# A change to a kernel

A Trainium2 kernel in raw Bass. Each change is traced through the code before it is run; then its result is given, and at the end why.

## The inputs

From the reference program:

~~~python
D_MODEL = 2048
BATCH = 1
SEQ = 512
DEPTH = 1
HEAD_DIM = 128
GDN_HEADS = 8
GDN_WIDTH = GDN_HEADS * HEAD_DIM
GDN_CONV = 4
GDN_CHUNK = 64
MOBA_HEADS = 8
MOBA_WIDTH = MOBA_HEADS * HEAD_DIM
MOBA_BLOCK = 256
MOBA_TOPK = 3
MOBA_QCHUNK = 32
ROPE_THETA = 10000.0
EPS = 1e-6
N_BRANCH = 2
SPLIT_SIZES = [3 * GDN_WIDTH, GDN_WIDTH, GDN_HEADS, GDN_HEADS,
               3 * MOBA_WIDTH, MOBA_WIDTH, N_BRANCH * D_MODEL]
SPLIT_POINTS = [int(s) for s in np.cumsum(SPLIT_SIZES)[:-1]]
IN_COLS = int(sum(SPLIT_SIZES))
kernel_name = "hybrid_gdn_moba_gated_merge"
_drawn_inputs = setup_inputs
def setup_inputs(seed: int = 0) -> dict:
    key = jax.random.key(seed)
    ks = jax.random.split(key, 14)
    f32 = jnp.float32
    x = jax.random.normal(ks[0], (BATCH, SEQ, D_MODEL), f32)
    norm_w = 1.0 + 0.02 * jax.random.normal(ks[1], (DEPTH, D_MODEL), f32)
    w_in = jax.random.normal(ks[2], (DEPTH, D_MODEL, IN_COLS), f32) * D_MODEL ** -0.5
    gdn_conv_w = jax.random.normal(ks[3], (DEPTH, GDN_CONV, 3 * GDN_WIDTH), f32) * GDN_CONV ** -0.5
    gdn_a_log = jnp.log(jax.random.uniform(ks[4], (DEPTH, GDN_HEADS), f32, 1.0, 16.0))
    dt = jnp.exp(jax.random.uniform(ks[5], (DEPTH, GDN_HEADS), f32, np.log(1e-3), np.log(1e-1)))
    gdn_dt_bias = dt + jnp.log(-jnp.expm1(-dt))
    gdn_norm_w = 1.0 + 0.02 * jax.random.normal(ks[6], (DEPTH, HEAD_DIM), f32)
    moba_q_norm_w = 1.0 + 0.02 * jax.random.normal(ks[7], (DEPTH, HEAD_DIM), f32)
    moba_k_norm_w = 1.0 + 0.02 * jax.random.normal(ks[8], (DEPTH, HEAD_DIM), f32)
    w_out_gdn = jax.random.normal(ks[9], (DEPTH, GDN_WIDTH, D_MODEL), f32) * GDN_WIDTH ** -0.5
    w_out_moba = jax.random.normal(ks[10], (DEPTH, MOBA_WIDTH, D_MODEL), f32) * MOBA_WIDTH ** -0.5
    w_o = jax.random.normal(ks[11], (DEPTH, D_MODEL, D_MODEL), f32) * D_MODEL ** -0.5
    return {"x": x, "norm_w": norm_w, "w_in": w_in, "gdn_conv_w": gdn_conv_w,
            "gdn_a_log": gdn_a_log, "gdn_dt_bias": gdn_dt_bias, "gdn_norm_w": gdn_norm_w,
            "moba_q_norm_w": moba_q_norm_w, "moba_k_norm_w": moba_k_norm_w,
            "w_out_gdn": w_out_gdn, "w_out_moba": w_out_moba, "w_o": w_o}
def setup_inputs(seed=0):
    import zlib
    import numpy as np
    out = dict(_drawn_inputs(seed))
    spreads = {}
    factors = {'norm_w': 5.157, 'gdn_norm_w': 8.0, 'moba_q_norm_w': 8.0, 'moba_k_norm_w': 8.0}
    for name, (base, spread) in spreads.items():
        noise = np.random.default_rng([zlib.crc32(name.encode()), seed]).standard_normal(out[name].shape)
        drawn = base * np.exp(spread * noise) if base else spread * noise
        out[name] = __import__('jax').numpy.asarray(drawn.astype(out[name].dtype))
    for name, factor in factors.items():
        out[name] = (out[name] * factor).astype(out[name].dtype)
    return out
~~~

## The kernel

This version passes the check below. Parts that the changes do not touch are left out, as marked.

~~~python
from contextlib import ExitStack
import numpy as np
import concourse.bass as bass
from concourse import mybir
F32 = mybir.dt.float32
F32R = mybir.dt.float32r
ALU = mybir.AluOpType
ACT = mybir.ActivationFunctionType
AX_X = mybir.AxisListType.X
P = 128
D = 2048
T = 512
NT = T // P
KT = D // P
H = 8
# ... lines 16 to 22 left out
COL_GATE = COL_MOBA + 4 * W
# ... lines 24 to 28 left out
NW = len(STRIPES)
N1 = NW * H
BA_G = 11
X_SPLIT = 3 * D // 4
HALF = T // 2
COLS = 512
UK = 2
UNIT = UK * COLS
RINGS = 4
SLOT_A, SLOT_B, SLOT_C = range(3)
NP = 7
P11, P12, PS1, PS2, PS4, PS3, P22 = range(NP)
# ... lines 41 to 43 left out
G_QUADS, Y_QUADS, W_QUADS = 4, 4, 2
Y0, YB, W0 = G_QUADS, G_QUADS + 2, G_QUADS + Y_QUADS
NQ = W0 + W_QUADS
BLOCK_E, BLOCK_ROW, BLOCK_COL = (0, 2, 1, 0), (0, 0, 1, 1), (0, 1, 1, 0)
BLOCK_PRODUCT = (P12, PS4, PS3, P22)
LEAD = RINGS
def ku(q):
    return 2 if Y0 <= q < W0 else 4
def unit(q, p=0, j=0):
    return sum(NP * ku(i) for i in range(q)) + p * ku(q) + j
def ended(q, p):
    return unit(q, p, ku(q) - 1) + 1
def formed(q, i, j):
    return sum(4 * ku(b) for b in range(q)) + i * ku(q) + j + 1
def op_loads(q, j, slot, nth):
    quads = sum(j < ku(b) for b in range(q))
    before = (1, N1 // RING, 1)[slot]
    return 16 * (before + (2, 1, 3)[slot] * quads + nth + 1)
def place(n):
    for q in range(NQ):
        if n < unit(q + 1):
            p, j = divmod(n - unit(q), ku(q))
            return q, p, j
# ... lines 67 to 76 stand in the diff
         unit(3, P22, 0): (OF_A, PS2), unit(4, P11, 0): (OF_A, PS4), unit(4, P11, 1): (OF_A, PS3),
         unit(4, P12, 1): (OF_A, P22),
         unit(4, PS4, 0): (OF_B, P11), unit(4, PS4, 1): (OF_B, P12), unit(4, PS3, 0): (OF_B, PS1),
# ... lines 80 to 87 left out
SEMS = """
# ... lines 89 to 97 left out
 vT_mm vb ks_mm vbk vn_mm vn st_mm st o_mm o_sq o_hi o_lo o_ss o_ln o_rn o_1 o_2 o_out
 zclamp zsig zs
 b_sq b_hi b_lo b_ss b_ln b_rn b_n b_cos b_sinlo b_sinhi b_rope bvT_mm bvT
# ... lines 101 to 107 stand in the diff
    xs = x[0]
    outs = out[0]
    w_in3 = w_in[0].rearrange("(k p) c -> p k c", p=P)
    wg3 = w_out_gdn[0].rearrange("(k p) c -> p k c", p=P)
    wm3 = w_out_moba[0].rearrange("(k p) c -> p k c", p=P)
# ... lines 113 to 118 stand in the diff
        def sb(name, shape, dt=F32, at=ctx):
            return at.enter_context(nc.sbuf_tensor(name, shape, dt))
# ... lines 121 to 130 left out
        h_hi32, h_hi = sb_both("h_hi", [P, KT, T], ctx)
        h_lo32, h_lo = sb_both("h_lo", [P, KT, T], ctx)
        late = ExitStack()
        ops = sb("operands", [P, 3, 4, UNIT], at=late)
# ... lines 135 to 137 left out
        late = ExitStack()
        E = [sb(f"e_block{i}", [P, 2, COLS], at=late) for i in range(3)]
        late.close()
        sg = sb("sg", [P, 2, 2, T])
# ... lines 142 to 144 left out
        lnscale = sb("lnscale", [P, 1])
        ones_f = sb("ones_f", [P, P])
# ... lines 147 to 152 stand in the diff
        ba = mgt[:, 0, :6 * NT * H].rearrange("p (b t h) -> p b t h", b=6, t=NT)
        alog, dtb = mgt[:, 1, 0:H], mgt[:, 1, H:2 * H]
        ssx, rsx = mgt[:, 1, 2 * H:2 * H + NT], mgt[:, 1, 2 * H + NT:2 * H + 2 * NT]
        late = ExitStack()
        ring_hi = sb("ring_hi", [P, RINGS, UNIT], F32R, at=late)
        ring_lo = sb("ring_lo", [P, RINGS, UNIT], F32R, at=late)
        S32, S = sb_both("sums", [P, 3, 2, 8, HALF], late)
# ... lines 160 to 227 left out
        def sums(i, which):
            return S[:, i, (which, 1 - which, which)[i]]
        def sums32(i):
            return S32[:, i, (1, 0, 1)[i]]
        def region(arr, kh, th):
            return arr[:, 8 * kh:8 * kh + 8, th * HALF:(th + 1) * HALF]
        hi, lo, sm = (h_hi, h_hi32), (h_lo, h_lo32), (S, S32)
        regions = (((hi, 0, 0), (lo, 0, 0), (hi, 1, 0), (lo, 1, 0), (hi, 0, 1), (lo, 0, 1), (lo, 1, 1)),
                   ((sm, 0, 0), (sm, 0, 1), (sm, 1, 0), (sm, 1, 1), (hi, 1, 1), (hi, 1, 0), (hi, 0, 1)))
        def branch_part(b, p, which, f32=False):
            both, i, j = regions[b][p]
            arr = both[1 if f32 else 0]
            full = arr[:, i, j] if both is sm else region(arr, i, j)
            return full[:, 4 * which:4 * which + 4, :]
        def stage(b):
# ... lines 243 to 253 stand in the diff
            kh, th = {P11: (0, 0), P12: (1, 0), PS3: (0, 1), P22: (1, 1)}[p]
            return region(h_hi, kh, th)[:, k, tok], region(h_lo, kh, th)[:, k, tok]
        def right(q, kb, cb, j):
            k = kb * UK * ku(q) + UK * j
            if q < Y0:
                src, c = w_in3, COL_GATE + 2 * COLS * q
            elif q < W0:
                src, c = (wg3, wm3)[(q - Y0) // 2], 2 * COLS * (q % 2)
            else:
                src, c = wo3, 2 * COLS * (q - W0)
# ... lines 264 to 273 left out
        op_loaded = ((s["x_loaded0"], s["x_loaded1"], s["x_loaded2"], s["x_loaded3"]),
# ... lines 275 to 278 left out
        x_res = (s["x_res0"], s["x_res1"], s["x_res2"])
# ... lines 280 to 283 left out
        def _(sp):
# ... lines 285 to 366 left out
            def load_gate(q, i):
# ... lines 368 to 375 left out
                if q >= YB:
# ... lines 377 to 379 left out
                    sp.dma_start(part_tile(b), m_dram[q - YB, i]).then_inc(gate_loaded[b % 2], 16)
            def load_x(q, i):
# ... lines 382 to 388 left out
                sp.dma_start(E[e][:], token_block(xs, q, i)).then_inc(x_res[e], 16)
            def quad_loads(q):
# ... lines 391 to 397 left out
                if q == Y0 - 1:
                    sp.wait_ge(s["pe_unit"], ended(q, PS1))
                    sp.wait_ge(s["o_out"], 16 * H)
                    sp.dma_start(stage(0), o_dram[0:H].rearrange("k p t -> p k t")).then_inc(s["stage_a"], 16)
# ... lines 402 to 412 left out
                if q == Y0 - 1:
                    sp.wait_ge(s["pe_unit"], ended(q, PS4))
                    sp.wait_ge(s["ob_out"], 16 * H)
                    sp.dma_start(stage(1), o_dram[H:].rearrange("k p t -> p k t")).then_inc(s["stage_b"], 16)
                if Y0 <= q < W0:
                    load_gate(q, 3)
                if q + 1 < NQ:
# ... lines 420 to 428 stand in the diff
        def _(pool):
# ... lines 430 to 442 left out
            def head(h, p):
# ... lines 444 to 449 stand in the diff
                        .then_inc(s["ob_out"], 16)
                pool.wait_ge(s["Ln"], h + 1)
# ... lines 452 to 457 stand in the diff
                    pool.wait_ge(s["s_mm"], 4 * h)
# ... lines 459 to 492 stand in the diff
                    pool.wait_ge(s["g_sig"], 3 * (4 * q + i) + 3)
                    pool.dma_start(g_dram[q, i], flat(E[e])).then_inc(e_stored[e], 16)
                elif q < YB:
                    pool.wait_ge(s["y_g"], 4 * (q - Y0) + i + 1)
                    pool.dma_start(m_dram[q - Y0, i], flat(E[e])).then_inc(e_stored[e], 16)
# ... lines 498 to 537 stand in the diff
        def _(pe):
            def products(slot, k0, k1):
# ... lines 540 to 547 left out
                if k1 == KT:
                    mm.then_inc(s["win_done"], 1)
            def products_half(slot, half):
                tok = slice(half * T // 2, (half + 1) * T // 2)
# ... lines 552 to 629 left out
            def ma(h, k):
                src = (xb, xa, xb)[k]
# ... lines 632 to 717 left out
            def head(h, p):
# ... lines 719 to 816 left out
            def beta_alpha(half):
                tok = slice(half * T // 2, (half + 1) * T // 2)
# ... lines 819 to 863 left out
            last = H - 1
# ... lines 865 to 895 left out
            def product_unit(q, p, j):
# ... lines 897 to 902 left out
                for t in range(2):
# ... lines 904 to 906 left out
                    for kk in range(UK):
                        k = UK * j + kk
                        c = slice(kk * COLS, (kk + 1) * COLS)
                        a_hi, a_lo = left(q, p, k, t)
# ... lines 911 to 953 left out
        def _(act):
# ... lines 955 to 1077 left out
            def head(h, p):
# ... lines 1079 to 1144 left out
            last = H - 1
# ... lines 1146 to 1196 left out
            def op_hi(n):
# ... lines 1198 to 1200 left out
                else:
                    act.wait_ge(s["pe_unit"], n - LEAD + 1)
                if p in (P11, P12, PS4):
                    act.wait_ge(op_loaded[SOURCE[p]][j], op_loads(q, j, SOURCE[p], (P11, P12, PS4).index(p) // 2))
                else:
                    act.wait_ge(s["t_formed"], formed(q, (PS1, PS2, PS3, P22).index(p), j))
                act.activation(ring_hi[:, n % RINGS, :], ops[:, SOURCE[p], j, :], ACT.Copy).then_inc(s["op_hi"], 1)
            head(last, last - 1)
            def copy_out(q, p):
                e = {P11: 0, PS1: 1, PS2: 2, PS3: 0}[p]
                act.wait_ge(s["pe_unit"], ended(q, p))
                if p == PS3:
                    if q < YB:
                        act.wait_ge(e_stored[0], stored(q, 0))
                    else:
                        act.wait_ge(s["yT_mm"], 4 * (q - YB) + 1)
                elif q > 0:
# ... lines 1218 to 1220 left out
                    else:
                        act.wait_ge(s["yT_mm"], 4 * (q - 1 - YB) + i + 1)
                for t in range(2):
                    act.activation(E[e][:, t, :], bank[2 * PAIR[p] + t][:], ACT.Copy).then_inc(s["e_copy"], 1)
# ... lines 1225 to 1228 left out
            def merged_copy(q, i):
                b = 4 * (q - YB) + i
                act.wait_ge(s["yT_mm"], b + 1)
                k = 8 * (q - YB) + 4 * BLOCK_COL[i]
                tok = slice(BLOCK_ROW[i] * HALF, (BLOCK_ROW[i] + 1) * HALF)
                for d in range(2):
# ... lines 1235 to 1280 stand in the diff
                else:
                    act.wait_ge(s["a_step"], STEP_AT[phase, p])
                    src = branch_part(b, p, 1, True)
                act.wait_ge(s["pe_unit"], PART_FREE[b][p])
                act.activation(branch_part(b, p, 0), src, ACT.Copy).then_inc(s["a_hi"], 1)
# ... lines 1286 to 1288 left out
            op_hi(2)
            zsig(last, 1)
            op_hi(3)
# ... lines 1292 to 1298 stand in the diff
            pTc(last, 1)
            op_hi(6)
# ... lines 1301 to 1306 stand in the diff
                            unit(W0, PS1, 2): PS2, unit(W0, PS2, 1): PS4, unit(W0, PS2, 3): PS3,
                            unit(W0, PS4, 1): P22}
            for n in range(8, N_UNITS):
                op_hi(n)
                for q in range(W0):
# ... lines 1312 to 1314 left out
                    for i in range(4):
                        if q < Y0 and n == ended(q, BLOCK_PRODUCT[i]) + LEAD + 1:
                            gate_sigmoid(q, i)
# ... lines 1318 to 1328 stand in the diff
                    merged_hi(merged_hi_at[n])
        @block.vector
        def _(dve):
# ... lines 1332 to 1338 left out
            def cgrow(h):
                dve.wait_ge(s["cgrow_mm"], h + 1)
                dve.wait_ge(s["cg_dts"], h)
                for t in range(NT):
                    dve.scalar_tensor_tensor(dT[:, tile4(t)], G2[:, tile4(t)], hcol[:, HC_CG, t:t + 1],
                                             plane(C_DMASK), ALU.subtract, ALU.add).then_inc(s["cg_arg"], 1)
# ... lines 1345 to 1363 left out
            def sq_lo(h, c):
                k = ("gk", "gq")[c]
                dve.wait_ge(s["sq_hi"], 2 * h + c + 1)
                dve.tensor_tensor(rawc_r[k][:, 4:], rawc[k][:, 4:], onorm_r[:].bitcast(F32), ALU.subtract).then_inc(s["sq_lo"], 1)
# ... lines 1368 to 1467 left out
            def b_norm(h, c):
                r, w = ((kr, R_KW), (qr, R_QW))[c]
                x_ = pt[:, c, :]
                lo, hi = slice(0, P // 2), slice(P // 2, P)
# ... lines 1472 to 1483 left out
                dve.tensor_tensor(r[:], r[:], pt[:, 3, :], ALU.add).then_inc(s["b_rope"], 1)
            def bvTs(h):
                dve.wait_ge(s["bvT_mm"], h + 1)
                dve.wait_ge(s["pv_mm"], h)
                dve.tensor_copy(vT[:], A2[:]).then_inc(s["bvT"], 1)
            def softmax_max(h, t):
                ps = (A0, A1)[t % 2]
                dve.wait_ge(s["s_mm"], 4 * h + t + 1)
# ... lines 1492 to 1504 left out
            def attn_out(h):
                dve.wait_ge(s["pv_mm"], h + 1)
                dve.wait_ge(s["zs"], 2 * h + 2)
                dve.tensor_tensor(pr1[:], A0[:], zB[:], ALU.mult).then_inc(s["ob"], 1)
            def head(h, p):
                n = h * NW
                if p is None:
# ... lines 1512 to 1519 left out
                    sq_lo(h, 0)
# ... lines 1521 to 1526 stand in the diff
                    zclamp(p, 1)
                    softmax_max(p, 1)
                    softmax_norm(p, 0)
# ... lines 1530 to 1535 stand in the diff
                    conv(h, 0)
                    split(n + 2, 2)
# ... lines 1538 to 1543 stand in the diff
                kT(h)
                silu(h, 1)
# ... lines 1546 to 1551 stand in the diff
                split(n + 4, 0)
# ... lines 1553 to 1560 stand in the diff
                ma(h, 0)
# ... lines 1562 to 1569 stand in the diff
                b_lo(h, 0)
# ... lines 1571 to 1587 left out
            last = H - 1
# ... lines 1589 to 1605 left out
            dve.tensor_tensor(w16s[:, :, 1, :], w16[:], w16s[:, :, 0, :].bitcast(F32), ALU.subtract).then_inc(s["w16_lo"], 1)
# ... lines 1607 to 1614 left out
            def decays():
# ... lines 1616 to 1620 left out
                dve.tensor_tensor(ab, ab, parts[:, :, 1, :], ALU.add).then_inc(s["hc_set"], 1)
# ... lines 1622 to 1631 left out
            def cumulated():
# ... lines 1633 to 1638 left out
                dve.tensor_tensor(ba[:, 3], ba[:, 2], ba[:, 1], ALU.subtract).then_inc(s["ba_step"], 1)
            def head_columns():
# ... lines 1641 to 1643 left out
                for kind, b in ((HC_G, 5), (HC_CG, 1), (HC_B, 0), (HC_KD, 3), (HC_GL, 2)):
                    dve.tensor_copy(hc[:, :, kind, :], ba[:, b].rearrange("p t h -> p h t")).then_inc(s["hc_set"], 1)
                for kind, b in ((HC_NB, 0), (HC_NBE, 4)):
# ... lines 1647 to 1652 stand in the diff
            def op_lo(n):
                q, p, j = place(n)
                dve.wait_ge(s["op_hi"], n + 1)
# ... lines 1656 to 1659 left out
                dve.tensor_tensor(ring_lo[:, n % RINGS, :], ops[:, SOURCE[p], j, :],
                                  ring_hi[:, n % RINGS, :].bitcast(F32), ALU.subtract).then_inc(s["op_lo"], 1)
            head(last, last - 1)
# ... lines 1663 to 1669 stand in the diff
            def block_add(q, i):
                e, p = BLOCK_E[i], BLOCK_PRODUCT[i]
                dve.wait_ge(s["pe_unit"], ended(q, p))
# ... lines 1673 to 1680 left out
                elif q < W0:
                    b = 4 * (q - Y0) + i
                    dve.wait_ge(gate_loaded[b % 2], 16 * (b // 2 + 1 + max(0, b // 2 - 3)))
                    dve.tensor_tensor(flat(E[e]), flat(E[e]), gate_tile(b), ALU.mult).then_inc(s["y_g"], 1)
# ... lines 1685 to 1726 stand in the diff
                if p == PS1:
                    a_step(n, dst, st21, st22, ALU.add)
                elif p == PS2:
# ... lines 1730 to 1734 left out
            def branch_lo(phase, p):
                b = phase - OF_A
                if p in (P11, P12, P22):
                    src = stage_part(b, *{P11: (0, 0), P12: (1, 0), P22: (1, 1)}[p])
                else:
# ... lines 1740 to 1785 stand in the diff
            op_lo(5)
            softmax_max(last, 3)
# ... lines 1788 to 1797 stand in the diff
                               unit(4, PS2, 0): (OF_B, PS1), unit(4, PS2, 1): (OF_B, PS2),
                               unit(4, PS4, 0): (OF_B, PS4), unit(5, PS4, 1): (OF_B, PS3)}
            branch_lo_at = {unit(3, PS3, 2): (OF_A, P11), unit(3, PS3, 3): (OF_A, P12), unit(3, P22, 0): (OF_A, PS1),
# ... lines 1801 to 1805 left out
            for n in range(8, N_UNITS):
                q, p, j = place(n)
                op_lo(n)
                for qb in range(NQ):
                    for pb in range(NP):
                        if n == ended(qb, pb) + LEAD - 1:
                            if qb >= W0 and pb in (P11, PS1, PS2, PS3):
# ... lines 1813 to 1829 stand in the diff
                    branch_lo(*branch_lo_at[n])
                if n == unit(W0 - 1, PS1, 0):
                    merged_lo(P11)
# ... lines 1833 to 1853 stand in the diff
                    merged_lo(PS3)
                elif n == unit(W0, PS4, 2):
# ... lines 1856 to 1886 left out
        args.append(nc.dram_tensor(name, a.shape, mybir.dt.from_np(a.dtype), kind="ExternalInput").ap())
# ... lines 1888 to 1891 left out
~~~

## The check

Each version is built for the chip and then run in the instruction-level simulator with its race detector on. The run must end, and the outputs must be finite and agree with the reference within bounds. A version can fail by a data race, a semaphore race, a deadlock, NaN or inf, wrong values, a read of memory that it has not written, or a refusal by the build. The simulator fills memory that was never written with NaN and refuses most reads of bytes that still belong to an earlier tile.

## Change 1, to the kernel above

~~~diff
--- before.py
+++ after.py
@@ -67,10 +67,9 @@
     return NQ, 0, n - unit(NQ)
 N_UNITS = unit(NQ)
 OWN, OF_A, OF_B, OF_MERGED = range(4)
-STEP_AT = {(OWN, PS1): 3, (OWN, PS2): 5, (OWN, PS4): 7,
-           (OF_A, PS1): 8, (OF_A, PS2): 9, (OF_A, PS4): 10, (OF_A, PS3): 11,
-           (OF_B, PS1): 12, (OF_B, PS2): 13, (OF_B, PS4): 14, (OF_B, PS3): 15,
-           (OF_MERGED, PS1): 17, (OF_MERGED, PS2): 19, (OF_MERGED, PS4): 21}
+STEP_AT = {(OF_A, PS1): 11, (OF_A, PS2): 12, (OF_A, PS4): 13, (OF_A, PS3): 14,
+           (OF_B, PS1): 15, (OF_B, PS2): 16, (OF_B, PS4): 17, (OF_B, PS3): 18,
+           (OF_MERGED, PS1): 20, (OF_MERGED, PS3): 21, (OF_MERGED, PS2): 22, (OF_MERGED, PS4): 23}
 PART_FREE = ((ended(3, P11), ended(3, P11), ended(3, P12), ended(3, P12), ended(3, PS3), ended(3, PS3), ended(3, P22)),
              (ended(3, PS1), ended(3, PS1), ended(3, PS2), ended(3, PS2), ended(3, P22), ended(5, PS1), ended(5, PS4)))
 HI_AT = {unit(3, PS3, 0): (OF_A, P11), unit(3, PS3, 1): (OF_A, P12), unit(3, PS3, 2): (OF_A, PS1),
@@ -101,7 +100,7 @@
  s_mm s_mask s_max s_nmax s_exp s_rec s_norm pT_mm pT pv_mm ob ob_out
  t_formed op_hi op_lo pe_unit e_copy c_add g_clamp g_sig y_g y_sum yT_mm mg_copy
  gate_loaded0 gate_loaded1 x_res0 x_res1 x_res2
- e_stored0 e_stored1 e_stored2 stage_a stage_b a_step a3_step a_hi a_lo
+ e_stored0 e_stored1 e_stored2 stage_a stage_b a_step own_stored a_hi a_lo
 """.split()
 def hybrid_layer(nc, x, norm_w, w_in, gdn_conv_w, gdn_a_log, gdn_dt_bias, gdn_norm_w, moba_q_norm_w,
                  moba_k_norm_w, w_out_gdn, w_out_moba, w_o, consts, rope, out):
@@ -113,6 +112,7 @@
     wo3 = w_o[0].rearrange("(k p) c -> p k c", p=P)
     o_dram = nc.dram_tensor("branch_outputs", (2 * H, P, T), F32, kind="Internal").ap()
     g_dram = nc.dram_tensor("gates", (G_QUADS, 4, P, 2 * COLS), F32, kind="Internal").ap()
+    own_dram = nc.dram_tensor("row_sums", (4, P, 8, HALF), F32, kind="Internal").ap()
     m_dram = nc.dram_tensor("branch_a", (2, 4, P, 2 * COLS), F32, kind="Internal").ap()
     ctx = ExitStack()
     with ctx:
@@ -147,6 +147,7 @@
         ones = sb("ones", [P, P], F32R)
         mean = sb("mean", [P, P], F32R)
         chan = sb("chan", [P, P])
+        own = sg[:].rearrange("p a b t -> p (a b t)").rearrange("p (k t) -> p k t", t=HALF)
         zB, zt = mgt[:, 0, :], mgt[:, 1, :]
         baT = sg[:4 * H, 0, 0, :]
         ab = mgt[:, 1, P:P + NT * 2 * H].rearrange("p (t c) -> p t c", t=NT)
@@ -243,11 +244,23 @@
             return S32[:, 2 * b].rearrange("p h k t -> p (h k t)").rearrange("p (k t) -> p k t", t=T)
         def stage_part(b, kh, th):
             return stage(b)[:, 4 * kh:4 * kh + 4, th * HALF:(th + 1) * HALF]
+        def merged_hi_plane(p):
+            return {P11: region(h_hi, 0, 0), P12: region(h_hi, 1, 0), PS1: S[:, 0, 0], PS2: S[:, 1, 0], PS4: S[:, 1, 1],
+                    PS3: region(h_hi, 0, 1), P22: region(h_hi, 1, 1)}[p]
+        def merged_lo_plane(p):
+            return {P11: S[:, 2, 0], P12: S[:, 2, 1], PS1: S[:, 0, 1], PS2: region(h_lo, 0, 0), PS4: region(h_lo, 1, 0),
+                    PS3: region(h_lo, 0, 1), P22: region(h_lo, 1, 1)}[p]
+        def merged_f32(p):
+            return {P11: region(h_lo32, 0, 0), P12: region(h_lo32, 1, 0), PS1: region(h_hi32, 1, 1),
+                    PS2: region(h_lo32, 0, 0), PS4: region(h_lo32, 1, 0), PS3: region(h_lo32, 0, 1),
+                    P22: region(h_lo32, 1, 1)}[p]
         def left(q, p, k, t):
             tok = slice(t * P, (t + 1) * P)
             if Y0 <= q < W0:
                 b = (q - Y0) // 2
                 return branch_part(b, p, 0)[:, k, tok], branch_part(b, p, 1)[:, k, tok]
+            if q >= W0:
+                return merged_hi_plane(p)[:, k, tok], merged_lo_plane(p)[:, k, tok]
             if p in (PS1, PS2, PS4):
                 i = (PS1, PS2, PS4).index(p)
                 return sums(i, 0)[:, k, tok], sums(i, 1)[:, k, tok]
@@ -420,9 +433,20 @@
                     load_third(q + 1)
                     if q + 1 == W0:
                         load_second(q + 1)
+            def load_own(i, dst, sem):
+                sp.wait_ge(s["own_stored"], 16 * 4)
+                sp.dma_start(dst, own_dram[i]).then_inc(sem, 16)
             load_first(0)
             load_third(0)
+            sp.wait_ge(s["o_out"], 16 * H)
+            load_own(0, sums32(0), s["stage_a"])
             load_second(0)
+            sp.wait_ge(s["s_mm"], 4 * H)
+            sp.wait_ge(s["b_rope"], 2 * H)
+            load_own(1, sums32(1), s["stage_b"])
+            load_own(2, sums32(2), x_res[1])
+            sp.wait_ge(s["win_done"], N1)
+            load_own(3, region(h_lo32, 0, 1), x_res[2])
             for q in range(NQ):
                 quad_loads(q)
         @block.gpsimd
@@ -444,6 +468,8 @@
                 pool.wait_ge(s["cg_dt"], h + 1)
                 pool.wait_ge(s["n3_mm"], h)
                 pool.tensor_tensor(q4(dTs), q4(dT), over(plane(C_STRICT)), ALU.mult).then_inc(s["cg_dts"], 1)
+                if h is last:
+                    store_own(0)
                 if p is not None:
                     pool.wait_ge(s["ob"], h)
                     pool.dma_start(o_dram[bass.ds(p + H, 1)].rearrange("o p t -> p (o t)"), pr1[:])\
@@ -452,6 +478,10 @@
                 pool.wait_ge(s["ma_mm"], 3 * h)
                 pool.tensor_tensor(q4(lm[1]), q4(Ln), over(plane(C_L32)), ALU.mult).then_inc(s["L32m"], 1)
                 pool.tensor_tensor(q4(lm[2]), q4(Ln), over(plane(C_L64)), ALU.mult).then_inc(s["L64m"], 1)
+                if h is last:
+                    store_own(1)
+                    store_own(2)
+                    store_own(3)
                 pool.wait_ge(s["rope_loaded"], 16)
                 for c, r in ((0, kr), (1, qr)):
                     pool.wait_ge(s["b_n"], 2 * h + c + 1)
@@ -459,34 +489,16 @@
                     pool.tensor_tensor(r[:], pt[:, c, :], cos, ALU.mult).then_inc(s["b_cos"], 1)
                 pool.wait_ge(s["o_2"], h + 1)
                 pool.dma_start(o_dram[bass.ds(h, 1)].rearrange("o p t -> p (o t)"), o1[:]).then_inc(s["o_out"], 16)
+            last = H - 1
+            def store_own(i):
+                pool.wait_ge(s["a_step"], (3, 5, 7, 10)[i])
+                pool.dma_start(own_dram[i], own).then_inc(s["own_stored"], 16)
             head(0, None)
-            with pool.Fori(1, H) as i:
+            with pool.Fori(1, H - 1) as i:
                 head(i, i - 1)
+            head(last, last - 1)
             pool.wait_ge(s["ob"], H)
             pool.dma_start(o_dram[2 * H - 1], pr1[:]).then_inc(s["ob_out"], 16)
-            def form_t1(q):
-                for j in range(ku(q)):
-                    pool.wait_ge(op_loaded[SLOT_A][j], op_loads(q, j, SLOT_A, 0))
-                    pool.wait_ge(op_loaded[SLOT_B][j], op_loads(q, j, SLOT_B, 0))
-                    pool.tensor_tensor(ops[:, SLOT_B, j, :], ops[:, SLOT_B, j, :], ops[:, SLOT_A, j, :], ALU.subtract)\
-                        .then_inc(s["t_formed"], 1)
-            def form_t2(q):
-                for j in range(ku(q)):
-                    pool.wait_ge(op_loaded[SLOT_C][j], op_loads(q, j, SLOT_C, 1))
-                    pool.wait_ge(s["op_lo"], unit(q, PS1, j) + 1)
-                    pool.tensor_tensor(ops[:, SLOT_B, j, :], ops[:, SLOT_C, j, :], ops[:, SLOT_B, j, :], ALU.subtract)\
-                        .then_inc(s["t_formed"], 1)
-            def form_t3(q):
-                for j in range(ku(q)):
-                    pool.wait_ge(op_loaded[SLOT_A][j], op_loads(q, j, SLOT_A, 1))
-                    pool.tensor_tensor(ops[:, SLOT_A, j, :], ops[:, SLOT_A, j, :], ops[:, SLOT_C, j, :], ALU.subtract)\
-                        .then_inc(s["t_formed"], 1)
-            def form_t4(q):
-                for j in range(ku(q)):
-                    pool.wait_ge(op_loaded[SLOT_C][j], op_loads(q, j, SLOT_C, 2))
-                    pool.wait_ge(s["t_formed"], formed(q, 1, j))
-                    pool.tensor_tensor(ops[:, SLOT_C, j, :], ops[:, SLOT_C, j, :], ops[:, SLOT_B, j, :], ALU.subtract)\
-                        .then_inc(s["t_formed"], 1)
             def store_block(q, i):
                 e = BLOCK_E[i]
                 if q < Y0:
@@ -498,40 +510,9 @@
                 elif q >= W0:
                     pool.wait_ge(s["c_add"], 2 * (4 * q + i) + 2)
                     pool.dma_start(token_block(outs, q, i), E[e][:]).then_inc(e_stored[e], 16)
-            a21, a21l, a21h = region(h_lo32, 0, 1), region(h_lo, 0, 1).bitcast(F32), region(h_hi, 0, 1).bitcast(F32)
-            a11h, a11l = region(h_hi, 0, 0).bitcast(F32), region(h_lo, 0, 0).bitcast(F32)
-            def own_s3():
-                pool.wait_ge(s["win_done"], N1)
-                pool.wait_ge(s["a_step"], 2)
-                pool.tensor_tensor(a21, a21l, a11l, ALU.subtract).then_inc(s["a3_step"], 1)
-                pool.wait_ge(s["a3_step"], 1)
-                pool.tensor_tensor(a21, a21, a21h, ALU.add).then_inc(s["a3_step"], 1)
-                pool.wait_ge(s["a3_step"], 2)
-                pool.tensor_tensor(a21, a21, a11h, ALU.subtract).then_inc(s["a3_step"], 1)
-            def merged_s3():
-                pool.wait_ge(s["a_step"], STEP_AT[OF_MERGED, PS1])
-                pool.wait_ge(s["a_lo"], 4 + 2 * NP + 1)
-                pool.tensor_tensor(a21, a21, a11h, ALU.subtract).then_inc(s["a3_step"], 1)
-                pool.wait_ge(s["a3_step"], 4)
-                pool.tensor_tensor(a21, a21, a11l, ALU.subtract).then_inc(s["a3_step"], 1)
-            form_t1(0)
-            own_s3()
             for q in range(NQ):
-                if q > 0:
-                    store_block(q - 1, 3)
-                form_t2(q)
-                if q == W0:
-                    merged_s3()
-                form_t3(q)
-                store_block(q, 0)
-                form_t4(q)
-                if q + 1 < NQ and q + 1 != W0:
-                    form_t1(q + 1)
-                store_block(q, 1)
-                store_block(q, 2)
-                if q + 1 == W0:
-                    form_t1(q + 1)
-            store_block(NQ - 1, 3)
+                for i in range(4):
+                    store_block(q, i)
             for e in range(3):
                 pool.wait_ge(e_stored[e], stored(NQ - 3, (3, 2, 1)[e]))
         @block.tensor
@@ -1235,46 +1216,34 @@
                     act.activation(h_lo32[:, k + 2 * d:k + 2 * d + 2, tok],
                                    bank[6 + d][:].rearrange("p (d t) -> p d t", d=2), ACT.Copy)\
                         .then_inc(s["mg_copy"], 1)
-            def sums_hi(phase, p):
-                i = (PS1, PS2, PS4).index(p)
-                act.wait_ge(s["a_step"], STEP_AT[phase, p])
-                if phase == OWN:
-                    act.wait_ge((s["o_ss"], s["pv_mm"], s["ob_out"])[i], (H, H, 16 * H)[i])
-                    src = sums32(i)
-                else:
-                    act.wait_ge(s["pe_unit"], ended(W0 - 1, PS2 if p == PS2 else P11))
-                    act.wait_ge(s["a_lo"], 4 + 2 * NP)
-                    src = sums32(2 if p == PS1 else i)
-                act.activation(sums(i, 0), src, ACT.Copy).then_inc(s["a_hi"], 1)
-            def quarter_hi(kh, th):
-                act.activation(region(h_hi, kh, th), region(h_lo32, kh, th), ACT.Copy).then_inc(s["a_hi"], 1)
-            def own_s3_hi():
-                act.wait_ge(s["a3_step"], 3)
-                act.wait_ge(s["win_done"], N1)
-                quarter_hi(0, 1)
+            def own_hi(p):
+                src, dst = {PS1: (sums32(0), sums(0, 0)), PS2: (sums32(1), sums(1, 0)), PS4: (sums32(2), sums(2, 0)),
+                            PS3: (region(h_lo32, 0, 1), region(h_hi, 0, 1))}[p]
+                act.wait_ge({PS1: s["stage_a"], PS2: s["stage_b"], PS4: x_res[1], PS3: x_res[2]}[p], 16)
+                if p == PS1:
+                    act.wait_ge(s["o_ss"], H)
+                elif p == PS2:
+                    act.wait_ge(s["pv_mm"], H)
+                elif p == PS4:
+                    act.wait_ge(s["ob_out"], 16 * H)
+                else:
+                    act.wait_ge(s["win_done"], N1)
+                act.activation(dst, src, ACT.Copy).then_inc(s["a_hi"], 1)
             def merged_hi(p):
-                if p == P11:
-                    act.wait_ge(s["mg_copy"], 4)
-                    act.wait_ge(s["pe_unit"], ended(YB - 1, P11))
-                    quarter_hi(0, 0)
-                elif p == P12:
-                    act.wait_ge(s["mg_copy"], 12)
-                    act.wait_ge(s["pe_unit"], ended(W0 - 1, PS3))
-                    quarter_hi(1, 0)
-                elif p == PS3:
-                    act.wait_ge(s["a3_step"], 5)
-                    act.wait_ge(s["pe_unit"], ended(W0 - 1, P22))
-                    quarter_hi(0, 1)
-                elif p == P22:
-                    act.wait_ge(s["mg_copy"], 16)
-                    act.wait_ge(s["pe_unit"], ended(W0 - 1, PS4))
-                    quarter_hi(1, 1)
-                else:
-                    sums_hi(OF_MERGED, p)
+                if p in (P11, P12, P22):
+                    act.wait_ge(s["mg_copy"], {P11: 4, P12: 12, P22: 16}[p])
+                else:
+                    act.wait_ge(s["a_step"], STEP_AT[OF_MERGED, p])
+                if p == P22:
+                    act.wait_ge(s["a_lo"], 4 + 2 * NP + 3)
+                act.wait_ge(s["pe_unit"], {P11: ended(YB - 1, P11), P12: ended(W0 - 1, PS3), PS1: ended(W0 - 1, P11),
+                                           PS2: ended(W0 - 1, PS1), PS4: ended(W0 - 1, PS2), PS3: ended(W0 - 1, P22),
+                                           P22: ended(W0 - 1, PS4)}[p])
+                act.activation(merged_hi_plane(p), merged_f32(p), ACT.Copy).then_inc(s["a_hi"], 1)
             def branch_hi(phase, p):
                 b = phase - OF_A
                 if p in (P11, P12, P22):
-                    act.wait_ge(s["stage_a" if b == 0 else "stage_b"], 16)
+                    act.wait_ge(s["stage_a" if b == 0 else "stage_b"], 32)
                     if b == 1:
                         act.wait_ge(s["a_lo"], 4 + NP)
                     src = stage_part(b, *{P11: (0, 0), P12: (1, 0), P22: (1, 1)}[p])
@@ -1292,7 +1261,6 @@
             softmax(last, 0)
             op_hi(4)
             softmax(last, 1)
-            sums_hi(OWN, PS1)
             pTc(last, 0)
             op_hi(5)
             softmax(last, 2)
@@ -1301,6 +1269,7 @@
             softmax(last, 3)
             pTc(last, 2)
             op_hi(7)
+            own_hi(PS1)
             pTc(last, 3)
             copy_out(0, P11)
             merged_hi_at = {unit(W0 - 1, P12, 1): P11, unit(W0, P11, 3): P12, unit(W0, P12, 2): PS1,
@@ -1318,11 +1287,11 @@
                         if q >= YB and n == ended(q, BLOCK_PRODUCT[i]) + LEAD + 2:
                             merged_copy(q, i)
                 if n == unit(0, PS1, 1):
-                    sums_hi(OWN, PS2)
+                    own_hi(PS2)
                 if n == unit(0, PS2, 1):
-                    sums_hi(OWN, PS4)
+                    own_hi(PS4)
                 if n == unit(0, PS2, 3):
-                    own_s3_hi()
+                    own_hi(PS3)
                 if n in HI_AT:
                     branch_hi(*HI_AT[n])
                 if n in merged_hi_at:
@@ -1521,6 +1490,9 @@
                     cgrow(h)
                 else:
                     columns(h)
+                    if h is last:
+                        own_step(1)
+                        own_step(2)
                     split(n + 1, 1)
                     cgrow(h)
                     softmax_max(p, 0)
@@ -1530,6 +1502,8 @@
                     zmul(p, 1)
                     softmax_max(p, 2)
                     softmax_norm(p, 1)
+                    if h is last:
+                        own_step(3)
                     softmax_max(p, 3)
                     softmax_norm(p, 2)
                     softmax_norm(p, 3)
@@ -1538,6 +1512,8 @@
                     silu(h, 0)
                     attn_out(p)
                     sq_lo(h, 0)
+                    if h is last:
+                        own_step(4)
                 conv(h, 1)
                 norm(h, 0)
                 split(n + 3, 3)
@@ -1546,6 +1522,8 @@
                 kk(h)
                 sq_lo(h, 1)
                 UT(h)
+                if h is last:
+                    own_step(5)
                 norm(h, 1)
                 LT(h)
                 qk(h)
@@ -1553,8 +1531,12 @@
                 n1(h)
                 conv(h, 2)
                 n2(h)
+                if h is last:
+                    own_step(6)
                 silu(h, 2)
                 n3(h)
+                if h is last:
+                    own_step(7)
                 n4(h)
                 vTs(h)
                 zclamp(h, 0)
@@ -1562,8 +1544,14 @@
                 split(n + 5, 1)
                 zmul(h, 0)
                 mb(h, 0)
+                if h is last:
+                    own_step(8)
                 ma(h, 1)
+                if h is last:
+                    own_step(9)
                 mb(h, 1)
+                if h is last:
+                    own_step(10)
                 ma(h, 2)
                 mb(h, 2)
                 split(n + 6, 2)
@@ -1647,6 +1635,37 @@
                     dve.tensor_scalar(hc[:, :, kind, :], ba[:, b].rearrange("p t h -> p h t"), -1.0, None, ALU.mult)\
                         .then_inc(s["hc_set"], 1)
                 dve.wait_ge(s["hc_set"], 2 + NHC)
+            a11h, a11l = region(h_hi, 0, 0).bitcast(F32), region(h_lo, 0, 0).bitcast(F32)
+            a12h, a12l = region(h_hi, 1, 0).bitcast(F32), region(h_lo, 1, 0).bitcast(F32)
+            a21h, a21l = region(h_hi, 0, 1).bitcast(F32), region(h_lo, 0, 1).bitcast(F32)
+            a22h, a22l = region(h_hi, 1, 1).bitcast(F32), region(h_lo, 1, 1).bitcast(F32)
+            def a_step(n, dst, a, b, op):
+                dve.wait_ge(s["a_step"], n - 1)
+                dve.tensor_tensor(dst, a, b, op).then_inc(s["a_step"], 1)
+            def own_step(n):
+                if n == 1:
+                    dve.tensor_tensor(own, a21h, a22h, ALU.add).then_inc(s["a_step"], 1)
+                elif n == 2:
+                    a_step(2, own, own, a21l, ALU.add)
+                elif n == 3:
+                    a_step(3, own, own, a22l, ALU.add)
+                elif n == 4:
+                    dve.wait_ge(s["own_stored"], 16)
+                    a_step(4, own, own, a11h, ALU.subtract)
+                elif n == 5:
+                    a_step(5, own, own, a11l, ALU.subtract)
+                elif n == 6:
+                    dve.wait_ge(s["own_stored"], 32)
+                    a_step(6, own, a12h, own, ALU.subtract)
+                elif n == 7:
+                    a_step(7, own, own, a12l, ALU.add)
+                elif n == 8:
+                    dve.wait_ge(s["own_stored"], 48)
+                    a_step(8, own, a21h, a11h, ALU.subtract)
+                elif n == 9:
+                    a_step(9, own, own, a21l, ALU.add)
+                else:
+                    a_step(10, own, own, a11l, ALU.subtract)
             head(0, None)
             with dve.Fori(1, H - 1) as i:
                 head(i, i - 1)
@@ -1663,7 +1682,7 @@
             def residual(q, p):
                 e, nth = {P11: (0, 1), PS1: (1, 1), PS2: (2, 1), PS3: (0, 2)}[p]
                 dve.wait_ge(s["pe_unit"], ended(q, p))
-                dve.wait_ge(x_res[e], 16 * ((2 if e == 0 else 1) * (q - W0) + nth))
+                dve.wait_ge(x_res[e], 16 * ((2, 1, 1)[e] * (q - W0) + nth + (0, 1, 1)[e]))
                 for t in range(2):
                     dve.tensor_tensor(E[e][:, t, :], bank[2 * PAIR[p] + t][:], E[e][:, t, :], ALU.add)\
                         .then_inc(s["e_copy"], 1)
@@ -1685,42 +1704,18 @@
                     if q >= YB:
                         dve.wait_ge(s["y_g"], b + 1)
                         dve.tensor_tensor(flat(E[e]), flat(E[e]), part_tile(b), ALU.add).then_inc(s["y_sum"], 1)
-            a11h, a11l = region(h_hi, 0, 0).bitcast(F32), region(h_lo, 0, 0).bitcast(F32)
-            a12h, a12l = region(h_hi, 1, 0).bitcast(F32), region(h_lo, 1, 0).bitcast(F32)
-            a21h, a21l = region(h_hi, 0, 1).bitcast(F32), region(h_lo, 0, 1).bitcast(F32)
-            a22h, a22l = region(h_hi, 1, 1).bitcast(F32), region(h_lo, 1, 1).bitcast(F32)
-            merged21, merged22 = region(h_lo32, 0, 1), region(h_lo32, 1, 1)
-            def a_step(n, dst, a, b, op):
-                dve.wait_ge(s["a_step"], n - 1)
-                dve.tensor_tensor(dst, a, b, op).then_inc(s["a_step"], 1)
-            def own_step(n):
-                if n == 1:
-                    dve.wait_ge(s["o_out"], 16 * H)
-                    dve.tensor_tensor(sums32(0), a21h, a22h, ALU.add).then_inc(s["a_step"], 1)
-                elif n == 2:
-                    a_step(2, sums32(0), sums32(0), a21l, ALU.add)
-                elif n == 3:
-                    a_step(3, sums32(0), sums32(0), a22l, ALU.add)
-                elif n == 4:
-                    dve.wait_ge(s["s_mm"], 4 * H)
-                    a_step(4, sums32(1), sums32(0), a11h, ALU.subtract)
-                elif n == 5:
-                    a_step(5, sums32(1), sums32(1), a11l, ALU.subtract)
-                elif n == 6:
-                    a_step(6, sums32(2), a12h, sums32(1), ALU.subtract)
-                else:
-                    a_step(7, sums32(2), sums32(2), a12l, ALU.add)
             def lo_part(n, dst, src, hi):
                 dve.wait_ge(s["a_hi"], n)
                 dve.tensor_tensor(dst, src, hi.bitcast(F32), ALU.subtract).then_inc(s["a_lo"], 1)
-            def sums_lo(n, i, src):
-                lo_part(n, sums(i, 1), src, sums(i, 0))
-            def quarter_lo(n, kh, th):
-                lo_part(n, region(h_lo, kh, th), region(h_lo32, kh, th), region(h_hi, kh, th))
+            def own_lo(p):
+                hi, lo, src = {PS1: (sums(0, 0), sums(0, 1), sums32(0)), PS2: (sums(1, 0), sums(1, 1), sums32(1)),
+                               PS4: (sums(2, 0), sums(2, 1), sums32(2)),
+                               PS3: (region(h_hi, 0, 1), region(h_lo, 0, 1), region(h_lo32, 0, 1))}[p]
+                lo_part(p - 1, lo, src, hi)
             def branch_step(phase, p):
                 b = phase - OF_A
                 dst, n = branch_part(b, p, 1, True), STEP_AT[phase, p]
-                dve.wait_ge(s["stage_a" if b == 0 else "stage_b"], 16)
+                dve.wait_ge(s["stage_a" if b == 0 else "stage_b"], 32)
                 dve.wait_ge(s["pe_unit"], PART_FREE[b][p])
                 st11, st12 = stage_part(b, 0, 0), stage_part(b, 1, 0)
                 st21, st22 = stage_part(b, 0, 1), stage_part(b, 1, 1)
@@ -1740,46 +1735,75 @@
                     src = branch_part(b, p, 1, True)
                 lo_part(4 + NP * b + p + 1, branch_part(b, p, 1), src, branch_part(b, p, 0))
             def merged_step(n):
-                if n == 16:
+                a11, a12, s1 = merged_f32(P11), merged_f32(P12), merged_f32(PS1)
+                a21, a22 = region(h_lo32, 0, 1), merged_f32(P22)
+                if n == 19:
                     dve.wait_ge(s["mg_copy"], 14)
-                    dve.wait_ge(s["a_hi"], 4 + 2 * NP)
-                    a_step(16, sums32(2)[:, 4:8], merged21[:, 4:8], merged22[:, 4:8], ALU.add)
-                elif n == 17:
+                    dve.wait_ge(s["pe_unit"], ended(W0 - 1, PS4))
+                    a_step(19, s1[:, 4:8], a21[:, 4:8], a22[:, 4:8], ALU.add)
+                elif n == 20:
                     dve.wait_ge(s["mg_copy"], 16)
-                    a_step(17, sums32(2)[:, 0:4], merged21[:, 0:4], merged22[:, 0:4], ALU.add)
-                elif n == 18:
-                    dve.wait_ge(s["pe_unit"], ended(W0 - 1, PS2))
-                    a_step(18, sums32(1), sums32(2), a11h, ALU.subtract)
-                elif n == 19:
-                    dve.wait_ge(s["a_lo"], 4 + 2 * NP + 1)
-                    a_step(19, sums32(1), sums32(1), a11l, ALU.subtract)
-                elif n == 20:
-                    a_step(20, sums32(2), a12h, sums32(1), ALU.subtract)
-                else:
-                    dve.wait_ge(s["a_lo"], 4 + 2 * NP + 2)
-                    a_step(21, sums32(2), sums32(2), a12l, ALU.add)
+                    a_step(20, s1[:, 0:4], a21[:, 0:4], a22[:, 0:4], ALU.add)
+                elif n == 21:
+                    a_step(21, a21, a21, a11, ALU.subtract)
+                elif n == 22:
+                    dve.wait_ge(s["a_hi"], 4 + 2 * NP + 1)
+                    a_step(22, a11, a21, a22, ALU.add)
+                else:
+                    dve.wait_ge(s["a_hi"], 4 + 2 * NP + 2)
+                    a_step(23, a12, a12, a11, ALU.subtract)
             def merged_lo(p):
-                n = 4 + 2 * NP + p + 1
                 if p == PS1:
                     dve.wait_ge(s["pe_unit"], ended(W0 - 1, P12))
-                    sums_lo(n, 0, sums32(2))
-                elif p == PS2:
-                    sums_lo(n, 1, sums32(1))
-                elif p == PS4:
-                    sums_lo(n, 2, sums32(2))
-                else:
-                    quarter_lo(n, *{P11: (0, 0), P12: (1, 0), PS3: (0, 1), P22: (1, 1)}[p])
+                lo_part(4 + 2 * NP + p + 1, merged_lo_plane(p), merged_f32(p), merged_hi_plane(p))
+            def form_t1(q, j):
+                dve.wait_ge(op_loaded[SLOT_A][j], op_loads(q, j, SLOT_A, 0))
+                dve.wait_ge(op_loaded[SLOT_B][j], op_loads(q, j, SLOT_B, 0))
+                dve.tensor_tensor(ops[:, SLOT_B, j, :], ops[:, SLOT_B, j, :], ops[:, SLOT_A, j, :], ALU.subtract)\
+                    .then_inc(s["t_formed"], 1)
+            def form_t2(q, j):
+                dve.wait_ge(op_loaded[SLOT_C][j], op_loads(q, j, SLOT_C, 1))
+                dve.wait_ge(s["op_hi"], unit(q, PS1, j) + 1)
+                dve.wait_ge(s["t_formed"], formed(q, 0, j))
+                dve.tensor_tensor(ops[:, SLOT_B, j, :], ops[:, SLOT_C, j, :], ops[:, SLOT_B, j, :], ALU.subtract)\
+                    .then_inc(s["t_formed"], 1)
+            def form_t3(q, j):
+                dve.wait_ge(op_loaded[SLOT_A][j], op_loads(q, j, SLOT_A, 1))
+                dve.tensor_tensor(ops[:, SLOT_A, j, :], ops[:, SLOT_A, j, :], ops[:, SLOT_C, j, :], ALU.subtract)\
+                    .then_inc(s["t_formed"], 1)
+            def form_t4(q, j):
+                dve.wait_ge(op_loaded[SLOT_C][j], op_loads(q, j, SLOT_C, 2))
+                dve.wait_ge(s["t_formed"], formed(q, 1, j))
+                dve.tensor_tensor(ops[:, SLOT_C, j, :], ops[:, SLOT_C, j, :], ops[:, SLOT_B, j, :], ALU.subtract)\
+                    .then_inc(s["t_formed"], 1)
+            def forms(q, p, j):
+                if p == (P12 if q == W0 else P11) and q > 0:
+                    form_t1(q, j)
+                late = 0 if ku(q) == 4 else 1
+                if late and (p, j) == (PS1, 1):
+                    form_t2(q, 0)
+                elif late and (p, j) == (PS2, 0):
+                    form_t2(q, 1)
+                elif not late and p == PS1:
+                    form_t2(q, j)
+                if p == PS2:
+                    form_t3(q, j)
+                if late and (p, j) == (PS3, 1):
+                    form_t4(q, 0)
+                elif late and (p, j) == (P22, 0):
+                    form_t4(q, 1)
+                elif not late and p == PS3:
+                    form_t4(q, j)
             op_lo(1)
-            own_step(1)
-            own_step(2)
-            own_step(3)
             zclamp(last, 1)
             op_lo(2)
+            form_t1(0, 0)
             softmax_max(last, 0)
             zmul(last, 1)
             op_lo(3)
             softmax_norm(last, 0)
             softmax_max(last, 1)
+            form_t1(0, 1)
             op_lo(4)
             softmax_max(last, 2)
             softmax_norm(last, 1)
@@ -1788,10 +1812,10 @@
             softmax_norm(last, 2)
             op_lo(6)
             softmax_norm(last, 3)
-            own_step(4)
+            form_t1(0, 2)
             op_lo(7)
-            sums_lo(1, 0, sums32(0))
-            own_step(5)
+            form_t1(0, 3)
+            own_lo(PS1)
             attn_out(last)
             branch_steps_at = {unit(3, PS3, 0): (OF_A, PS1), unit(3, PS3, 1): (OF_A, PS2),
                                unit(3, P22, 3): (OF_A, PS4), unit(4, P11, 0): (OF_A, PS3),
@@ -1813,17 +1837,14 @@
                                 residual(qb, pb)
                             if pb in BLOCK_PRODUCT:
                                 block_add(qb, BLOCK_PRODUCT.index(pb))
+                forms(q, p, j)
                 if q == 0:
-                    if (p, j) == (PS1, 1):
-                        own_step(6)
-                    elif (p, j) == (PS1, 2):
-                        sums_lo(2, 1, sums32(1))
-                    elif (p, j) == (PS2, 0):
-                        own_step(7)
+                    if (p, j) == (PS1, 2):
+                        own_lo(PS2)
                     elif (p, j) == (PS2, 2):
-                        sums_lo(3, 2, sums32(2))
+                        own_lo(PS4)
                     elif (p, j) == (PS4, 0):
-                        quarter_lo(4, 0, 1)
+                        own_lo(PS3)
                 if n in branch_steps_at:
                     branch_step(*branch_steps_at[n])
                 if n in branch_lo_at:
@@ -1833,21 +1854,19 @@
                 elif n == unit(W0, P11, 3):
                     merged_lo(P12)
                 elif n == unit(W0, P12, 1):
-                    merged_step(16)
+                    merged_step(19)
                 elif n == unit(W0, P12, 2):
-                    merged_step(17)
+                    merged_step(20)
                 elif n == unit(W0, P12, 3):
                     merged_lo(PS1)
                 elif n == unit(W0, PS1, 0):
-                    merged_step(18)
+                    merged_step(21)
                 elif n == unit(W0, PS1, 1):
-                    merged_step(19)
-                elif n == unit(W0, PS1, 2):
-                    merged_step(20)
+                    merged_step(22)
                 elif n == unit(W0, PS1, 3):
                     merged_lo(PS2)
                 elif n == unit(W0, PS2, 0):
-                    merged_step(21)
+                    merged_step(23)
                 elif n == unit(W0, PS2, 2):
                     merged_lo(PS4)
                 elif n == unit(W0, PS4, 0):
~~~

### Trace

1. The diff in order.
   - `STEP_AT`: the own phase goes, branch steps become 11..18, merged steps 20..23. `a3_step` gives way to `own_stored`.
   - `own_dram` (4 planes) is added; `own` is a view of `sg`.
   - `merged_hi_plane`, `merged_lo_plane`, `merged_f32` and a `left` arm for `q >= W0` are added.
   - SP: `load_own` 0..3, signalled on `stage_a`, `stage_b`, `x_res[1]`, `x_res[2]`.
   - Pool: `store_own` in the last head, the last head peeled, all forms and the S3 arithmetic removed.
   - ACT: `own_hi`, a new `merged_hi`, `branch_hi` waits for 32.
   - DVE: `own_step` 1..10 in the last head, residual offset, `own_lo`, merged steps 19..23, `form_t1`..`form_t4` and new call places.

2. Does `own` fit? `sg` is [P,2,2,512], 2048 floats per partition; the view is 8 x 256 = 2048. Each `own_dram[i]` is P x 8 x 256. Hidden uses of `sg` inside a head are left out; no verdict rests on them.

3. Can `own` be overwritten under its store? Store 0 waits `a_step` 3, and `own_step(4)` waits `own_stored` 16. Store 1 waits 5, step 6 waits 32. Store 2 waits 7, step 8 waits 48. Store 3 waits 10. SP waits 64 before any reload, so all four DRAM planes have landed. The algebra gives A21+A22, then minus A11, then A12 minus that, then A21-A11, each with hi and lo parts.

4. Does the last head deadlock? Pool reaches store 0 after `cg_dts`, while DVE needs only `cgrow` and the softmax of the previous head before step 3. Pool has given `L32m` and `L64m` before it waits for steps 5, 7, 10. DVE reaches step 10 after `mb(h, 1)`, before `b_lo(h, 0)`. The printed lines show no cycle. `h is last` compares 7 with 7 in the peeled call and is false for 0 and for the loop value.

5. Shared counters. `stage_a` and `stage_b` take 16 from `load_own` and 16 from the stage, so the branch waits of 32 match. `x_res[1]` and `x_res[2]` take one extra 16, matched by `(0, 1, 1)[e]`. `own_hi` raises `a_hi` in the order PS1, PS2, PS4, PS3 to 1..4, and `own_lo` uses `p - 1` = 1, 2, 3, 4.

6. Do the SP writes into `sums32(1)` and `sums32(2)` hit live head buffers? SP waits `s_mm` 32 and `b_rope` 16, where DVE program order stood before. The overlay lines are left out, so this stays open without counting as a fault.

7. Forms. With ku = 4: t1 at P11 for q > 0 (placed by hand for q = 0), t2 at PS1, t3 at PS2, t4 at PS3, each at its j, so `t_formed` rises in the order of `formed`. With ku = 2: t2(0) at (PS1,1), t2(1) and t3(0) at (PS2,0), t3(1) at (PS2,1), t4(0) at (PS3,1), t4(1) at (P22,0). `op_lo` of (PS2,1) needs t2(1), issued one unit earlier; (P22,1) needs t4(1), issued at (P22,0). At W0 t1 comes at P12, before PS1. The overwrites of slot B follow `op_lo` of the same j on the same in-order queue. `form_t2` waits `formed(q, 0, j)`, DVE's own earlier increment, before reading t1.

8. Merged planes, first products. P11 reads f32 at `h_lo32`(0,0), hi to `h_hi`(0,0), lo to `S[:, 2, 0]`. P12 puts its lo in `S[:, 2, 1]`. Both leave the f32 source whole. PS1 is formed in `h_hi32`(1,1) after `ended(W0 - 1, PS4)`, which frees branch B's PS4 part. P22's hi goes there only after `a_lo` 21, PS1's lo. These close.

9. Step 21 makes A21-A11 in `h_lo32`(0,1). Step 22, `a_step(22, a11, a21, a22, ALU.add)`, makes A21-A11+A22 in `h_lo32`(0,0), after `a_hi` 19 has shown that ACT finished with A11. The value, S2, is right.

10. Who still needs S2 in `h_lo32`(0,0)? `merged_step(23)` is `a_step(23, a12, a12, a11, ALU.subtract)`, with `a11 = merged_f32(P11)`, the same region. It must read full S2 for A12 - S2.

11. What happens to that region between 22 and 23? `merged_step(22)` is at `unit(W0, PS1, 1)`. At `unit(W0, PS1, 3)` comes `merged_lo(PS2)`: destination `region(h_lo, 0, 0)`, source `region(h_lo32, 0, 0)`, subtracting `S[:, 1, 0]`. `h_lo32, h_lo = sb_both(...)` are the same bytes in two dtypes, as the old `quarter_lo` also used in place. S2 is therefore replaced by its rounding remainder. `merged_step(23)` comes at `unit(W0, PS2, 0)`, one unit later.

12. In the old code step 20 read `sums32(1)` at `unit(W0, PS1, 2)`, before `merged_lo(PS2)` at (PS1,3) wrote over it in place. The diff removes that early place and puts the subtraction at (PS2,0). The PS4 operand is thus A12 minus a tiny remainder in place of A12 - S2, and the merged products are wrong by whole terms.

13. Is the read in step 23 ordered after the write by `merged_lo(PS2)`? Both are on DVE. The write raises `a_lo` to 4 + 14 + 3 + 1 = 22. Step 23 waits only `a_step` 22 and `a_hi` 20, both reachable without it. The Trainium skill (VectorE, on DRAIN) states that a same-engine read after write is not made safe by the drain and needs the semaphore, although one intervening op removed the staleness it measured.

14. Could another wait between them carry `a_lo` 22? `op_lo(unit(W0, PS2, 0))` waits for `op_hi` of that unit, whose ring slot needs `pe_unit` n - 3, the end of (PS1,0). PE does not need S2's lo for PS1. `merged_hi(PS4)` waits for step 23 itself. None carries it. The old step 19 waited `a_lo` 19 before reading `a11l`, which DVE had written a quadrant earlier, so this kernel orders even distant DVE reads by semaphore.

15. Remaining places: PS3 splits in place at (0,1) after step 22 has read it. PS4's f32 overwrites A12 only after `a_hi` 20. P22 is untouched until its split. These close.

16. Weighing: one misplaced step gives two faults on every schedule, an unwaited DVE read of `h_lo32`(0,0) just rewritten by DVE, and a wrong PS4 operand. The race detector would meet the read during the run, before outputs are compared. If it lets distant in-order DVE pairs pass, the wrong PS4 operand is still a fault. The forecast is a data race.

Verdict before the run: it fails with a data race (chance of passing: 4 in 100).

### Result

The version failed with a data race.

~~~text
RaceCondition: Single-core race (core 0)
READ(h_lo) without proper synchronization with prior op WRITE(h_lo_r) which is DVE instruction #1267, but this READ is only synchronized with DVE instructions through #1260.
Prior Instruction I-9151 : DVE TensorTensor wait:S[a_hi]>=22 out=[dt.float32r@h_lo_r_set:[[8192, 128], [512, 8], [1, 256]]] in=[dt.float32@h_lo_set:[[8192, 128], [512, 8], [1, 256]], dt.float32@sums_r_set+4096:[[12288, 128], [1, 2048]]] op=AluOpType.subtract  update:S[a_lo]++1
Current Instruction I-9158 : DVE TensorTensor wait:S[a_step]>=22 out=[dt.float32@h_lo_set+4096:[[8192, 128], [512, 8], [1, 256]]] in=[dt.float32@h_lo_set+4096:[[8192, 128], [512, 8], [1, 256]], dt.float32@h_lo_set:[[8192, 128], [512, 8], [1, 256]]] op=AluOpType.subtract  update:S[a_step]++1
~~~

## Trying a fix

Steps 11 and 13 found it: #1267 (I-9151, `a_hi` 22) is `merged_lo(PS2)`, and I-9158 (`a_step` 22) is `merged_step(23)`, covered only through #1260. S2 must be read before its in-place split, so step 23 returns to (PS1,2); a mere wait would leave wrong values.

~~~diff
--- before.py
+++ after.py
@@ -1864,8 +1864,8 @@
                 elif n == unit(W0, PS1, 1):
                     merged_step(22)
+                elif n == unit(W0, PS1, 2):
+                    merged_step(23)
                 elif n == unit(W0, PS1, 3):
                     merged_lo(PS2)
-                elif n == unit(W0, PS2, 0):
-                    merged_step(23)
                 elif n == unit(W0, PS2, 2):
                     merged_lo(PS4)
~~~

At (PS1,2) `merged_step(23)` reads full S2, with step 22 covered by `a_step` 22, and the split follows in DVE order. `a_hi` 20 comes from P12, well before, so no cycle appears. Its destination, A12, has been split into `S[:, 2, 1]` by then. The orders of `a_step`, `a_hi` and `a_lo` stay the same, and no space is added. The rest of the output quadrants had not run, so a hidden fault remains possible there. Chance of passing: 87 in 100.

The patched version passed the check.

The pass confirms the forecast: moving `merged_step(23)` orders its read of S2 before the split, with counts and planes unchanged; the patched version was not run on a chip. The patch cures the fault without an added wait. It gives up no part of the change, only the later place of step 23. For the other in-place splits of the merged planes, PS4, PS3 and P22, the printed lines show no later reader of the fp32 values, and the check found no other fault.

## Why change 1 failed

The VectorE page of the Trainium skill states that the drain does not make a same-engine read after write safe, and that AWS's compiler treats one as needing a semaphore. One intervening operation removed the staleness measured there, but the check asked for the semaphore. Before the change, the subtraction came ahead of the in-place split, so it read what the preceding merged step had left, ordered by `a_step`.

A chip would be harmed too (not run): once the earlier write has landed, which is likely with DVE operations in between, the PS4 operand is A12 minus the remainder, not A12 - S2.

The trace in hindsight. The trace's forecast was right, and for the real cause: steps 10 to 13 decided it, with step 14 excluding an indirect order. The writer's `a_hi` wait, which the message also shows, was not named in the trace.

Step 6 is false where it says "where DVE program order stood before": the removed `own_step(4)` carried `dve.wait_ge(s["s_mm"], 4 * H)`, which is 32. Of SP's two waits there, the `b_rope` 16 wait is the new one. Step 4 is false in its "only": before step 3 the DVE also goes through `columns(h)`, `split(n + 1, 1)`, `zclamp(p, 1)` and `zmul(p, 1)`, and through only part of the previous head's softmax.

The result settles step 16's doubt: the detector does not let this in-order DVE pair pass. The wrong PS4 operand of step 12 was not compared with the reference in the failing run, and the patched version has neither fault. Steps 2 and 6 left overlays open on unprinted lines; the patched version keeps them unchanged.

To carry over. When operands move to planes split in place (hi elsewhere, remainder over the fp32 source), list every later reader of the fp32 value and check that each read is ordered before the remainder is written. A reader after it gets the wrong value, and it must also be ordered behind that write by a wait or an explicit drain, even where both are on DVE.
